# A change to a kernel

A Trainium2 kernel in Tile. Each change is traced through the code before it is run; then its result is given, and at the end why.

## The inputs

From the reference program:

~~~python
D_MODEL = 1024
BATCH = 1
SEQ = 256
DEPTH = 2
EPS = 1e-6
MLA_HEADS = 8
MLA_Q_LORA = 256
MLA_KV_LORA = 128
MLA_NOPE = 128
MLA_ROPE = 64
MLA_V = 128
MLA_QK = MLA_NOPE + MLA_ROPE
MLA_IN = MLA_Q_LORA + MLA_KV_LORA + MLA_ROPE
ROPE_THETA = 10000.0
Q_BLOCK = 128
MLSTM_HEADS = 8
MLSTM_V = D_MODEL // MLSTM_HEADS
MLSTM_QK = MLSTM_V // 2
MLSTM_QK_TOT = MLSTM_HEADS * MLSTM_QK
MLSTM_V_TOT = MLSTM_HEADS * MLSTM_V
MLSTM_IN = 2 * MLSTM_QK_TOT + MLSTM_V_TOT + D_MODEL + 2 * MLSTM_HEADS
MLSTM_CHUNK = 64
CONV_W = 4
GATE_CAP = 15.0
D_FF = 7 * D_MODEL // 2
N_EXPERTS = 8
TOP_K = 2
N_EVEN = (DEPTH + 1) // 2
N_ODD = DEPTH // 2
kernel_name = 'hybrid_mla_mlstm_moe_trunk'
~~~

The reference program's inputs, by name, type and shape:

~~~text
x: float32 [1, 256, 1024]
positions: int32 [1, 256]
norm_mix: float32 [2, 1024]
norm_ffn: float32 [2, 1024]
final_norm: float32 [1024]
mla_w_in: float32 [1, 1024, 448]
mla_q_norm: float32 [1, 256]
mla_w_qb: float32 [1, 256, 1536]
mla_kv_norm: float32 [1, 128]
mla_w_kvb: float32 [1, 128, 2048]
mla_w_out: float32 [1, 1024, 1024]
mlstm_w_in: float32 [1, 1024, 3088]
mlstm_conv_w: float32 [1, 4, 1024]
mlstm_conv_b: float32 [1, 1024]
mlstm_gate_b: float32 [1, 16]
mlstm_head_norm: float32 [1, 1024]
mlstm_w_out: float32 [1, 1024, 1024]
ffn_w_gate: float32 [1, 1024, 3584]
ffn_w_up: float32 [1, 1024, 3584]
ffn_w_down: float32 [1, 3584, 1024]
moe_router: float32 [1, 1024, 8]
moe_w_gate: float32 [1, 8, 1024, 3584]
moe_w_up: float32 [1, 8, 1024, 3584]
moe_w_down: float32 [1, 8, 3584, 1024]
~~~

## The kernel

This version passes the check below. Parts that the changes do not touch are left out, as marked.

~~~python
from contextlib import ExitStack
from functools import partial
import numpy as np
import concourse.bass as bass
import concourse.tile as tile
from concourse import mybir
from concourse.masks import make_identity
from concourse._compat import with_exitstack
F32 = mybir.dt.float32
F32R = mybir.dt.float32r
BF16 = mybir.dt.bfloat16
I32 = mybir.dt.int32
AF = mybir.ActivationFunctionType
OP = mybir.AluOpType
AX = mybir.AxisListType
P = 128
S = 256
NT = S // P
D = 1024
KB = D // P
EPS = 1e-6
HEADS = 8
Q_LORA, KV_LORA, NOPE, ROPE, VD = 256, 128, 128, 64, 128
QK = NOPE + ROPE
MLA_IN = Q_LORA + KV_LORA + ROPE
DFF = 3584
NCH = DFF // 512
NE = 8
MASKED = -1e30
SHIFT = 1000.0
TWO_PI = 6.283185307179586
NB_RAW = 9
NB_HI = 4
NB_LO = 4
AHEAD = 3
WARM1 = 8
WARM2 = 2
FIRST = 2
SECOND = 3
T_LAG = 2
START0 = 5
START1 = 1
START2 = 6
START3 = 2
START4 = 4
EARLY = (4, 0, 0), (4, 0, 1), (0, 0, 0), (0, 0, 1)
def _parts_of_two_pi():
    parts, rest = [], TWO_PI
    for bits in (8, 8, 8):
        m, e = np.frexp(rest)
        piece = float(np.ldexp(np.floor(m * 2**bits), e - bits))
        parts.append(piece)
        rest -= piece
    parts.append(float(np.float32(rest)))
    return parts
@with_exitstack
def trunk(ctx: ExitStack, tc: tile.TileContext, out, rope_inv, x, positions, norm_mix, norm_ffn,
          final_norm, mla_w_in, mla_q_norm, mla_w_qb, mla_kv_norm, mla_w_kvb, mla_w_out, mlstm_w_in,
          mlstm_conv_w, mlstm_conv_b, mlstm_gate_b, mlstm_head_norm, mlstm_w_out, ffn_w_gate,
          ffn_w_up, ffn_w_down, moe_router, moe_w_gate, moe_w_up, moe_w_down):
    nc = tc.nc
    one = ctx.enter_context(tc.tile_pool(name="one", bufs=1))
    weights = ctx.enter_context(tc.tile_pool(name="weights", bufs=1))
    big = ctx.enter_context(tc.tile_pool(name="big", bufs=1))
    work = ctx.enter_context(tc.tile_pool(name="work", bufs=2))
    psum = ctx.enter_context(tc.tile_pool(name="psum", bufs=1, space=bass.MemoryType.PSUM))
    count = [0]
    def uniq(name):
        count[0] += 1
        return f"{name}_{count[0]}"
    def const(shape, dtype, name):
        return one.tile(shape, dtype, name=name, tag=name)
    def bigt(shape, dtype, name):
        return big.tile(shape, dtype, name=uniq(name), tag="big", bufs=6)
    SHARED = {"lat": "hid", "qr": "act", "rope_u": "ye_hi", "rope_v": "ye_lo", "pr": "act", "pT": "hid",
              "conv": "hid", "qks": "act", "y": "hid",
              "pack0": "hT_hi", "pack1": "hT_lo", "pack2": "ye_hi", "pos_i": "oh", "pos_f": "oh", "ang": "ohT", "turns": "ohT",
              "rows": "hT_hi", "rb": "oh", "g_rows": "oh", "nM": "ye_hi", "gr": "ohT", "Mr": "ohT"}
    def tmp(shape, dtype, name):
        tag = SHARED.get(name, name)
        return work.tile(shape, dtype, name=uniq(name), tag=tag, bufs={"act": 3, "junk": 1}.get(tag, 2))
    def ps(tag, shape, dtype=F32):
        return psum.tile(shape, dtype, name=uniq("ps_" + tag), tag=tag, bufs=4)
    def load(src, shape, key=None):
        if key in early:
            return early.pop(key)
        n = int(np.prod(shape[1:]))
        t = weights.tile([P, 2048], F32, name=uniq("raw"), tag="raw", bufs=NB_RAW)
        v = t[:, :n]
        if len(shape) == 3:
            v = v.rearrange("p (k c) -> p k c", k=shape[1])
        nc.sync.dma_start(v, src)
        return v
    early = {}
    held = []
    def load_early(src, key):
        early[key] = bigt([P] + list(src.shape[1:]), F32, "early")
        nc.gpsimd.dma_start(early[key], src)
    class Stream:
        def __init__(self):
            self.items, self.ready, self.later, self.at = [], [], [], 0
        def piece(self, src, shape, use, after=None, key=None):
            raw = []
            def get(j):
                if not raw:
                    raw.append(load(src, shape, key))
                v = raw[0]
                return split(v[:, 2 * j:2 * j + 2] if shape[1] == 4 else v[:, j])
            self.items.append((lambda: get(0), lambda w: use(0, w), None))
            self.items.append((lambda: get(1), lambda w: use(1, w), after))
        def fill(self, upto):
            while len(self.ready) < upto and self.at + len(self.ready) < len(self.items):
                self.ready.append(self.items[self.at + len(self.ready)][0]())
        def soon(self, n, f):
            self.later.append([n, f])
        def run(self):
            while self.at < len(self.items):
                self.fill(AHEAD + 1)
                _, use, after = self.items[self.at]
                use(self.ready.pop(0))
                self.at += 1
                for entry in list(self.later):
                    entry[0] -= 1
                    if entry[0] == 0:
                        self.later.remove(entry)
                        entry[1]()
                if after:
                    after()
    def split(v, sub=nc.vector):
        shape = list(v.shape)
        n = int(np.prod(shape[1:]))
        hi = weights.tile([P, 1024], F32R, name=uniq("whi"), tag="whi", bufs=NB_HI)[:, :n]
        lo = weights.tile([P, 1024], F32R, name=uniq("wlo"), tag="wlo", bufs=NB_LO)[:, :n]
        if len(shape) == 3:
            hi = hi.rearrange("p (k c) -> p k c", k=shape[1])
            lo = lo.rearrange("p (k c) -> p k c", k=shape[1])
        with ExitStack() as order:
            if held:
                for ins in held.pop(0):
                    order.enter_context(tc.issue_after(ins))
            nc.scalar.copy(hi, v)
            if sub:
                sub.tensor_sub(lo, v, hi.bitcast(F32))
        return hi, lo
    def mm3(o, l, r, start, stop):
        nc.tensor.matmul(o, l[0], r[0], start=start, stop=False)
        nc.tensor.matmul(o, l[0], r[1], start=False, stop=False)
        nc.tensor.matmul(o, l[1], r[0], start=False, stop=stop)
    def cols(w):
        return w.rearrange("(k p) c -> p k c", p=P)
# ... lines 151 to 156 left out
    PACKS = [("pack0", [(norm_mix[0:1].rearrange("l (b p) -> (l b) p", p=P), 8)]),
             ("pack1", [(mla_q_norm.rearrange("l (b p) -> (l b) p", p=P), 2), (mla_kv_norm, 1)]),
             ("pack2", [(norm_ffn.rearrange("l (b p) -> (l b) p", p=P), 16),
                        (norm_mix[1:2].rearrange("l (b p) -> (l b) p", p=P), 8),
                        (mlstm_conv_w.rearrange("o w (b p) -> (o w b) p", p=P), 32),
                        (mlstm_conv_b.rearrange("o (b p) -> (o b) p", p=P), 8),
                        (mlstm_head_norm.rearrange("o (b p) -> (o b) p", p=P), 8)])]
    NCOL = 83
    COL_MIX0, COL_Q, COL_KV, COL_FFN, COL_MIX1, COL_CW, COL_CB, COL_HN = 0, 8, 10, 11, 27, 35, 67, 75
    packs = []
    def load_pack(i, queue):
        name, parts = PACKS[i]
        n = sum(rows for _, rows in parts)
        pack = tmp([n, P], F32, name)
        at_row = 0
        for src, rows in parts:
            queue.dma_start(pack[at_row:at_row + rows], src)
            at_row += rows
        packs.append((pack, n))
    load_pack(0, nc.scalar)
    pos_i = tmp([NT, P], I32, "pos_i")
    nc.gpsimd.dma_start(pos_i, positions.rearrange("o (b p) -> (o b) p", p=P))
    inv = const([P, ROPE // 2], F32, "inv")
    nc.scalar.dma_start(inv, rope_inv.to_broadcast([P, ROPE // 2]))
# ... lines 181 to 188 left out
    nc.sync.dma_start(raw_g, cols(mlstm_w_in[0])[:, :, 3072:3088])
    wr = const([P, KB, NE], F32, "wr")
    nc.sync.dma_start(wr, cols(moe_router[0]))
    filler = const([P, 512], BF16, "filler")
    nc.vector.memset(filler, 1.0)
    def keep_warm(n):
        p = ps("b", [P, 512])
        for _ in range(n):
            nc.tensor.matmul(p, filler[:, :P], filler, start=True, stop=True)
# ... lines 198 to 219 left out
    slots = const([P, S], F32, "slots")
    nc.gpsimd.iota(slots, pattern=[[1, S]], base=-int(SHIFT), channel_multiplier=0,
                   allow_small_or_imprecise_dtypes=True)
    earlier = const([P, NE, NE], F32, "earlier")
    nc.gpsimd.memset(earlier, 1.0)
    nc.gpsimd.affine_select(out=earlier, in_=earlier, compare_op=OP.is_gt, fill=0.0, base=0,
                            pattern=[[1, NE], [-1, NE]], channel_multiplier=0)
    R = 32 + HEADS
    gg = const([P, NT, R], F32, "gg")
# ... lines 229 to 234 left out
    def to_columns(i, c0):
        pack, n = packs[i]
        p = ps("b", [P, n])
        nc.tensor.transpose(p, pack, ident[:n, :n])
        nc.vector.tensor_copy(col[:, c0:c0 + n], p)
    def gain(i):
        return col[:, i:i + 1]
    def rsqrt_steps(ssq, scales, name):
        n = ssq.shape[1]
        v = tmp([P, n], F32, name + "_v")
        y = tmp([P, n], F32, name + "_y")
# ... lines 246 to 252 left out
        if n <= NT:
            steps.append(partial(nc.vector.tensor_scalar, v, v, -0.5, None, op0=OP.mult))
        for _ in range(3):
            if n <= NT:
# ... lines 257 to 265 left out
    def rsqrt(ssq, scales, name):
        y, steps = rsqrt_steps(ssq, scales, name)
        for step in steps:
            step()
        return y
    def square_sum(src, acc):
        junk = tmp([P, 1024], BF16, "junk")[:, :int(np.prod(src.shape[1:]))]
        nc.scalar.activation(junk, src, AF.Square, accum_out=acc)
    class Turned:
        def __init__(self, gain0):
            self.gain0, self.p = gain0, {}
        def turn(self, b, h):
            for k in range(4 * h, 4 * h + 4):
                if b == 0 and k % 2 == 0:
                    self.p[k // 2] = ps("a", [P, 2, S])
                nc.tensor.transpose(self.p[k // 2][:, k % 2, b * P:(b + 1) * P], xs[:, b, k * P:(k + 1) * P], ident)
        def parts(self, h):
            if h == 0:
                self.pair = bigt([P, KB, S], F32R, "xT_hi"), bigt([P, KB, S], F32R, "xT_lo")
            for k in (4 * h, 4 * h + 2, 4 * h + 1, 4 * h + 3):
                last = gain_split(self.pair[0][:, k:k + 1], self.pair[1][:, k:k + 1], self.p[k // 2][:, k % 2:k % 2 + 1],
                           self.gain0 + k)
            held[:] = [[(), last], [(), held[-1] if held else (), last, last]][h]
        def done(self, b, h):
            if h == 1:
                for bb in range(NT):
                    self.turn(bb, b)
                self.parts(b)
            if (b, h) == (1, 1):
                self.ssq = tmp([P, NT], F32, "turned_s")
                for bb in range(NT):
                    square_sum(xs[:, bb], self.ssq[:, bb:bb + 1])
        def rsqrt(self, name):
            return rsqrt(self.ssq, [(0, NT, D)], name)
    def gain_split(hi, lo, t, i):
        n = t.shape[1]
        for j in range(n):
            first = nc.scalar.activation(hi[:, j], t[:, j], AF.Copy, scale=gain(i + j))
            second = nc.vector.scalar_tensor_tensor(lo[:, j], t[:, j], gain(i + j), hi[:, j].bitcast(F32),
                                                    op0=OP.mult, op1=OP.subtract)
        return first.ins, second.ins
    def tok(pair, k, b):
        return pair[0][:, k, b * P:(b + 1) * P], pair[1][:, k, b * P:(b + 1) * P]
    def at(pair, *idx):
        return pair[0][idx], pair[1][idx]
    def add_to_x(p, b, h):
        nc.vector.tensor_add(xs[:, b, h * 512:(h + 1) * 512], p, xs[:, b, h * 512:(h + 1) * 512])
    def in_order():
        return tc.manual_schedule(engines={nc.tensor.engine, nc.vector.engine, nc.scalar.engine})
    class Out:
        def __init__(self, w, done=None):
            self.w, self.done = w, done
            self.acc = {(b, h): ps("b", [P, 512]) for b in range(NT) for h in range(2)}
        def rows(self, i, pair, then=None):
            raw = load(cols(self.w)[:, 2 * i:2 * i + 2], [P, 2, D])
            wps = [split(raw[:, kk]) for kk in range(2)]
# ... lines 322 to 334 left out
    def rope_steps(dst, src, cb, sb, n, on=nc.vector):
        H = ROPE // 2
        cb = cb[:, None, :].to_broadcast([P, n, H])
        sb = sb[:, None, :].to_broadcast([P, n, H])
        steps = []
        for half, cu, cv, op in ((slice(0, H), cb, sb, on.tensor_sub), (slice(H, ROPE), sb, cb, on.tensor_add)):
            u = tmp([P, HEADS, H], F32, "rope_u")[:, :n]
            v = tmp([P, HEADS, H], F32, "rope_v")[:, :n]
            steps += [partial(on.tensor_mul, u, src[:, :, :H], cu),
                      partial(on.tensor_mul, v, src[:, :, H:], cv),
                      partial(op, dst[:, :, half], u, v)]
        return steps
    def rope(*args):
        for f in rope_steps(*args):
            f()
    first = ExitStack()
    first.enter_context(in_order())
    to_columns(0, 0)
    pos_f = tmp([NT, P], F32, "pos_f")
    nc.vector.tensor_copy(pos_f, pos_i)
    posp = ps("b", [P, NT])
    pos = const([P, NT], F32, "pos")
    ssq = tmp([P, NT], F32, "mix0_s")
    x_p = [ps("a", [P, 2, S]) for _ in range(KB // 2)]
    for b in range(NT):
# ... lines 360 to 362 left out
        if b == 0:
            nc.tensor.transpose(posp, pos_f, ident[:NT, :NT])
            nc.vector.tensor_copy(pos, posp)
        keep_warm((START1, START2)[b])
    ang = tmp([P, NT, ROPE // 2], F32, "ang")
    turns = tmp([P, NT, ROPE // 2], F32, "turns")
    magic = 1.5 * 2.0**23
    sin = const([P, NT, ROPE // 2], F32, "sin")
    cos = const([P, NT, ROPE // 2], F32, "cos")
    steps = [partial(nc.vector.tensor_scalar, ang[:, b], inv, pos[:, b:b + 1], None, op0=OP.mult) for b in range(NT)]
    steps += [partial(nc.vector.tensor_scalar, turns, ang, 1.0 / TWO_PI, magic, op0=OP.mult, op1=OP.add),
             partial(nc.vector.tensor_scalar, turns, turns, magic, None, op0=OP.subtract)]
    for part in _parts_of_two_pi():
        steps.append(partial(nc.vector.scalar_tensor_tensor, ang, turns, -part, ang, op0=OP.mult, op1=OP.add))
    steps += [partial(nc.vector.tensor_scalar, ang, ang, TWO_PI / 2, -TWO_PI / 2, op0=OP.min, op1=OP.max),
              partial(nc.vector.scalar_tensor_tensor, turns, ang, -1.0, ang, op0=OP.mult, op1=OP.max)]
    rx, more = rsqrt_steps(ssq, [(0, NT, D)], "mix0")
    steps += more
    def step(n=1):
        for _ in range(min(n, len(steps))):
            steps.pop(0)()
    aT = bigt([P, KB, S], F32R, "xT_hi"), bigt([P, KB, S], F32R, "xT_lo")
    def x_block(k):
        gain_split(aT[0][:, k:k + 1], aT[1][:, k:k + 1], x_p[k // 2][:, k % 2:k % 2 + 1], COL_MIX0 + k)
        step(2)
# ... lines 388 to 390 left out
    def in_split(i, sub=nc.vector):
        w = split(raw_in[i // 2][:, 2 * (i % 2):2 * (i % 2) + 2], sub)
        step(2)
        return w
    def in_products(i, w, b):
        for l, r in ((0, 0), (1, 0), (0, 1)):
            for kk in range(2):
                k = 2 * i + kk
                nc.tensor.matmul(proj[b][:, :MLA_IN], aT[l][:, k, b * P:(b + 1) * P], w[r][:, kk],
                                 start=k + l + r == 0, stop=k == KB - 1 and r == 1)
    def q_split(k, half, sub=nc.vector):
        return split(raw_qb[k][:, half * 4 * QK:(half + 1) * 4 * QK], sub)
    QSUB = nc.gpsimd, nc.gpsimd
    w_in = [in_split(0)]
    x_block(4)
    w_in.append(in_split(1))
    for k in (6, 5, 7):
        x_block(k)
    for i in range(2, 4):
        w_in.append(in_split(i, nc.gpsimd if i == 3 else nc.vector))
    for b in range(NT):
        in_products(0, w_in[0], b)
    to_columns(1, 8)
    wq_first = [q_split(0, 0, QSUB[0])]
    step(len(steps))
    nc.scalar.activation(sin, ang, AF.Sin)
    nc.scalar.activation(cos, turns, AF.Sin, scale=-1.0, bias=half_pi)
    for b in range(NT):
        in_products(1, w_in[1], b)
    wq_first.append(q_split(1, 0, QSUB[1]))
    for b in range(NT):
        in_products(2, w_in[2], b)
# ... lines 423 to 426 left out
    def lat_squares(b):
        square_sum(proj[b][:, :Q_LORA], ssq[:, b:b + 1])
        square_sum(proj[b][:, Q_LORA:Q_LORA + KV_LORA], ssq[:, NT + b:NT + b + 1])
    lat_p = [ps("a", [P, 2, S]) for _ in range(2)]
    lats = []
    for b in range(NT):
        in_products(3, w_in[3], b)
        lat = tmp([P, 512], F32, "lat")
        lats.append(lat)
        (nc.vector.tensor_copy, nc.scalar.copy)[b](lat[:, :MLA_IN], proj[b][:, :MLA_IN])
        if b == 0:
            lat_squares(b)
    for b in range(NT):
        lat = lats[b]
        nc.vector.tensor_copy(lat[:, 448:], proj[b][:, 384:448])
        for k in range(3):
            nc.tensor.transpose(lat_p[k % 2][:, k // 2, b * P:(b + 1) * P], lat[:, k * P:(k + 1) * P], ident)
        keep_warm((START3, START4)[b])
    by_two = [P, 2, NT]
    ssq2 = ssq.rearrange("p (a b) -> p a b", b=NT)
    r, more = rsqrt_steps(ssq, [(0, NT, Q_LORA), (NT, 2 * NT, KV_LORA)], "lat")
    r2 = r.rearrange("p (a b) -> p a b", b=NT)
    steps += [partial(nc.vector.tensor_mul, ssq2, ssq2, rx2[:, None, :].to_broadcast(by_two))] + more
# ... lines 450 to 458 left out
    def lat_block(k):
        gain_split(cT_hi[:, k:k + 1], cT_lo[:, k:k + 1], lat_p[k % 2][:, k // 2:k // 2 + 1], COL_Q + k)
# ... lines 461 to 467 left out
    def q_rotary(wq4, b):
        p = ps("a", [P, 4, ROPE])
        for k in range(2):
            mm3(p, tok(cT, k, b), at(wq4[k], slice(None), slice(None), slice(NOPE, QK)), k == 0, k == 1)
        return p
    def by_head(wq):
        return [tuple(w.rearrange("p (h c) -> p h c", h=4) for w in wk) for wk in wq]
    qr_first = [q_rotary(by_head(wq_first), b) for b in range(NT)]
    rows = tmp([P, 2, S], F32, "rows")
    rows_p = ps("b", [P, 2, S])
    for a in range(2):
        for b in range(NT):
            nc.tensor.matmul(rows_p[:, a, b * P:(b + 1) * P], r[:, 2 * a + b:2 * a + b + 1].to_broadcast([P, P]), ident,
                             start=True, stop=True)
    nc.scalar.activation(rows[:, 0], rows_p[:, 0], AF.Copy, scale=scale)
    nc.scalar.copy(rows[:, 1], rows_p[:, 1])
    first.close()
    to_columns(2, 11)
    rq = rows[:, 0][:, None, :].to_broadcast([P, 2, S])
    rkv = rows[:, 1][:, None, :].to_broadcast([P, 2, S])
    rot = bigt([P, HEADS // 2 + 2, S], F32, "rot")
    qrT, krT = rot[:, :HEADS // 2], rot[:, HEADS // 2:]
    nc.gpsimd.memset(krT, 0.0)
    def rotary_key():
        kr_p = ps("b", [P, S])
        for b in range(NT):
            kr = tmp([P, 2, ROPE], F32, "kr")
            cx = tmp([P, 2, ROPE // 2], F32, "cx")
            for i, table in enumerate((cos, sin)):
                nc.vector.tensor_scalar(cx[:, i], table[:, b], rx[:, b:b + 1], None, op0=OP.mult)
            rope(kr, lats[b][:, 384:].rearrange("p (n c) -> p n c", n=2), cx[:, 0], cx[:, 1], 2)
            nc.tensor.transpose(kr_p[:, b * P:(b + 1) * P], kr, ident)
        nc.scalar.copy(krT[:ROPE, 0], kr_p[:ROPE])
        nc.scalar.copy(krT[ROPE:, 1], kr_p[ROPE:])
    vt = bigt([P, NT, D], F32, "vt")
    probs, outs = [], []
    def attend(h, pr, q, k):
        s = ps("b", [P, 3, P])
        sf = s.rearrange("p a c -> p (a c)")
# ... lines 507 to 514 left out
        for b in range(NT):
            blk = slice(b, 2 * b + 1)
            nc.vector.tensor_reduce(nm[:, b:b + 1], s[:, blk], axis=AX.XY, op=OP.max, negate=True)
            nc.scalar.activation(pr[:, blk], s[:, blk], AF.Exp, bias=nm[:, b:b + 1], accum_out=sm[:, b:b + 1])
        nc.vector.reciprocal(sm, sm)
        for b in range(NT):
            blk = slice(b, 2 * b + 1)
            nc.vector.tensor_scalar(pr[:, blk], pr[:, blk], sm[:, b:b + 1], None, op0=OP.mult)
    def heads_out(h2):
        o = ps("a", [P, 2, S])
        for j in range(2):
            h = 2 * h2 + j
            t = ps("a", [P, 3, P])
            for i in range(3):
                nc.tensor.transpose(t[:, i], probs[h][:, i], ident)
            pT = tmp([P, 3, P], F32, "pT")
            nc.vector.tensor_copy(pT, t)
            nc.tensor.matmul(o[:, j], vt[:, 0, h * VD:(h + 1) * VD], pT[:, 0:2], start=True, stop=False)
            nc.tensor.matmul(o[:, j, P:], vt[:, 1, h * VD:(h + 1) * VD], pT[:, 2], start=False, stop=True)
        hi = tmp([P, 2, S], F32R, "hT_hi")
        lo = tmp([P, 2, S], F32R, "hT_lo")
        nc.scalar.copy(hi, o)
        nc.vector.tensor_sub(lo, o, hi.bitcast(F32))
        return hi, lo
    for half in range(2):
# ... lines 540 to 545 left out
        for b in range(NT):
            p = q_rotary(wq4, b) if half else qr_first[b]
            qr = tmp([P, 4, ROPE], F32, "qr")
            rope(qr, p, cq[:, b, 0], cq[:, b, 1], 4)
            qrs.append(qr)
        for h in range(hs, hs + 4, 2):
            p = ps("a", [P, 2, S])
# ... lines 553 to 570 left out
        for b in range(NT):
# ... lines 572 to 574 left out
            nc.scalar.copy(qrT[:, 2 * half:2 * half + 2, b * P:(b + 1) * P], t)
        pr4 = bigt([P, 4, 3, P], F32, "pr")
        for h in range(hs, hs + 4):
            if half and h % 2 == 0:
                outs.append(heads_out(h // 2 - 2))
            probs.append(pr4[:, h - hs])
            attend(h, probs[h], qT[:, h - hs], kT[:, h - hs])
    x_ffn = Turned(COL_FFN)
    out_mla = Out(mla_w_out[0], x_ffn.done)
    for h2 in range(HEADS // 2):
        if h2 >= 2:
            outs.append(heads_out(h2))
        if h2:
            out_mla.rows(h2 - 1, outs[h2 - 1])
    with in_order():
        out_mla.rows(HEADS // 2 - 1, outs[-1])
    class Chunk:
        def __init__(self, aT, r, nb, wg, wu, wd, c, down, before):
            self.nb, self.wd, self.c, self.down = nb, wd, c, down
            self.hid = []
            act = []
            for which, w in enumerate((wg, wu)):
                p = [ps("a", [P, 512]) for _ in range(nb)]
                for i in range(2):
                    raw = load(cols(w)[:, 4 * i:4 * i + 4, c * 512:(c + 1) * 512], [P, 4, 512])
                    for k2 in range(2):
                        wp = split(raw[:, 2 * k2:2 * k2 + 2])
                        for b in range(nb):
                            for kk in range(2):
                                k = 4 * i + 2 * k2 + kk
                                mm3(p[b], tok(aT, k, b), at(wp, slice(None), kk), k == 0, k == KB - 1)
                for b in range(nb):
                    if which == 0:
                        a = tmp([P, 512], F32, "act")
                        nc.scalar.activation(a, p[b], AF.Silu, scale=r[:, b:b + 1])
                        act.append(a)
                    else:
                        hid = tmp([P, 512], F32, "hid")
                        nc.vector.scalar_tensor_tensor(hid, p[b], r[:, b:b + 1], act[b], op0=OP.mult, op1=OP.mult)
                        self.hid.append(hid)
                if which == 0 and before:
                    before.transposed()
        def transposed(self, tags=("hT_hi", "hT_lo")):
            self.parts = parts = []
            for b in range(self.nb):
                t = ps("a", [P, 4, P])
                for j in range(4):
                    nc.tensor.transpose(t[:, j], self.hid[b][:, j * P:(j + 1) * P], ident)
                hi = tmp([P, 4, P], F32R, tags[0])
                lo = tmp([P, 4, P], F32R, tags[1])
                nc.scalar.copy(hi, t)
                nc.vector.tensor_sub(lo, t, hi.bitcast(F32))
                parts.append((hi, lo))
        def finish(self, i):
            k = 4 * self.c + 2 * i
            raw = load(cols(self.wd)[:, k:k + 2], [P, 2, D])
            self.down(self.c, i, self.parts, [split(raw[:, kk]) for kk in range(2)])
    aT = x_ffn.pair
    r = x_ffn.rsqrt("ffn0")
    acc_ffn = {}
    x_mix = Turned(COL_MIX1)
    def dense_down(c, i, parts, wps):
        final = c == NCH - 1 and i == 1
        order = [(kk, h, b) for kk in range(2) for h in range(2) for b in range(NT)]
        if final:
            order.sort(key=lambda o: o[1:])
        for kk, h, b in order:
            first = c == 0 and i + kk == 0
            if first:
                acc_ffn[b, h] = ps("b", [P, 512])
            mm3(acc_ffn[b, h], at(parts[b], slice(None), 2 * i + kk),
                at(wps[kk], slice(None), slice(h * 512, h * 512 + 512)), first, final and kk == 1)
            if final and kk == 1:
                add_to_x(acc_ffn[b, h], b, h)
                x_mix.done(b, h)
    last = None
    for c in range(NCH):
        ch = Chunk(aT, r, NT, ffn_w_gate[0], ffn_w_up[0], ffn_w_down[0], c, dense_down, last)
        if last:
            last.finish(0)
            if c == NCH - 1:
                ch.transposed(("ye_hi", "ye_lo"))
            last.finish(1)
        last = ch
    last.finish(0)
    with in_order():
        last.finish(1)
    aT = x_mix.pair
    w1 = mlstm_w_in[0]
    wg = weights.tile([P, KB, 2, 2 * HEADS], F32R, name=uniq("whi"), tag="whi", bufs=NB_HI)
    nc.scalar.copy(wg[:, :, 0], raw_g)
    nc.vector.tensor_sub(wg[:, :, 1], raw_g, wg[:, :, 0].bitcast(F32))
    qk = bigt([P, KB, S], F32, "qk")
    def by_channel(piece):
        p2 = [ps("a", [P, 2, S]) for _ in range(2)]
        for i in range(2):
            raw = load(cols(w1)[:, 4 * i:4 * i + 4, piece * 512:(piece + 1) * 512], [P, 4, 512])
            for k2 in range(2):
                wp = split(raw[:, 2 * k2:2 * k2 + 2])
                for j in range(4):
                    for kk in range(2):
                        k = 4 * i + 2 * k2 + kk
                        mm3(p2[j // 2][:, j % 2], at(wp, slice(None), kk, slice(j * P, (j + 1) * P)),
                            at(aT, slice(None), k), k == 0 and j % 2 == 0, k == KB - 1 and j % 2 == 1)
        return p2
    def convolved(c, p):
        src = tmp([P, S], F32, "qks")
        nc.vector.tensor_mul(src, p, rb)
        cv = tmp([P, S], F32, "conv")
        nc.scalar.activation(cv, src, AF.Identity, scale=gain(COL_CW + 3 * 8 + c), bias=gain(COL_CB + c))
        on = nc.vector
        for d in range(1, 4):
            on.scalar_tensor_tensor(cv[:, d:], src[:, :S - d], gain(COL_CW + (3 - d) * 8 + c), cv[:, d:],
                                    op0=OP.mult, op1=OP.add)
        nc.scalar.activation(qk[:, c], cv, AF.Silu)
    pq = by_channel(0)
    rx = x_mix.rsqrt("mix1")
    rb_p = ps("b", [P, S])
    for b in range(NT):
        nc.tensor.matmul(rb_p[:, b * P:(b + 1) * P], rx[:, b:b + 1].to_broadcast([P, P]), ident, start=True, stop=True)
    rb = tmp([P, S], F32, "rb")
    nc.scalar.copy(rb, rb_p)
    G = 2 * HEADS
    rows_p = ps("b", [2 * G, S])
    for k in range(KB):
        for n in range(2):
            nc.tensor.matmul(rows_p, wg[:, k].rearrange("p a c -> p (a c)"), aT[n][:, k],
                             start=k + n == 0, stop=k == KB - 1 and n == 1)
    g_rows = tmp([2 * G, S], F32, "g_rows")
    nc.vector.tensor_copy(g_rows, rows_p)
    gl = const([P, NT, G], F32, "gl")
    gates_p = ps("b", [P, NT, 2, G])
    for b in range(NT):
        nc.tensor.transpose(gates_p[:, b].rearrange("p a c -> p (a c)"), g_rows[:, b * P:(b + 1) * P], ident[:2 * G, :2 * G])
    nc.vector.tensor_copy(gl, gates_p[:, :, 0])
    nc.vector.tensor_add(gl, gl, gates_p[:, :, 1])
    for b in range(NT):
        nc.vector.scalar_tensor_tensor(gl[:, b], gl[:, b], rx[:, b:b + 1], gate_b, op0=OP.mult, op1=OP.add)
    nc.scalar.activation(gl, gl, AF.Tanh, scale=1.0 / 15.0)
    nc.vector.tensor_scalar(gl, gl, 15.0, None, op0=OP.mult)
    lf = const([P, NT, HEADS], F32, "lf")
    nc.scalar.activation(lf, gl[:, :, HEADS:], AF.Exp, scale=-1.0)
    nc.scalar.activation(lf, lf, AF.Ln, bias=1.0)
    Fp = ps("b", [P, NT, HEADS])
    nc.tensor.matmul(Fp[:, 0], upto, lf[:, 0], start=True, stop=True)
    nc.tensor.matmul(Fp[:, 1], ones, lf[:, 0], start=True, stop=False)
    nc.tensor.matmul(Fp[:, 1], upto, lf[:, 1], start=False, stop=True)
# ... lines 722 to 726 left out
    for b in range(NT):
        nc.tensor.transpose(gp[:, b * P:(b + 1) * P], gg[:, b], ident)
    gr = tmp([R, S], F32, "gr")
    nc.vector.tensor_copy(gr, gp)
    Mr = tmp([R, S], F32, "Mr")
    nc.vector.tensor_tensor_scan(Mr, gr, gr, 0.0, op0=OP.max, op1=OP.max)
    nM = tmp([R, 3, P], F32R, "nM")
    for blocks, src in ((slice(0, 2), Mr), (slice(2, 3), Mr[:, P:])):
        n = src.shape[1] // P
        src = src.rearrange("p (a c) -> p a c", a=n)
        nc.vector.tensor_scalar(nM[:, blocks], src, -1.0, None, op0=OP.mult)
        nc.vector.scalar_tensor_tensor(nM[32:, blocks], src[32:], -1.0, nM[32:, blocks].bitcast(F32),
                                       op0=OP.mult, op1=OP.subtract)
    Mp = ps("b", [P, NT, HEADS])
    for b in range(NT):
        nc.tensor.transpose(Mp[:, b], Mr[:HEADS, b * P:(b + 1) * P], ident[:HEADS, :HEADS])
    floor = const([P, NT, HEADS], F32, "floor")
    nc.vector.tensor_sub(floor, nF, Mp)
# ... lines 745 to 747 left out
    def by_token(c0):
        pv = [ps("a", [P, 512]) for _ in range(NT)]
        for i in range(2):
            raw = load(cols(w1)[:, 4 * i:4 * i + 4, c0:c0 + 512], [P, 4, 512])
            for k2 in range(2):
                wp = split(raw[:, 2 * k2:2 * k2 + 2])
                for b in range(NT):
                    for kk in range(2):
                        k = 4 * i + 2 * k2 + kk
                        mm3(pv[b], tok(aT, k, b), at(wp, slice(None), kk), k == 0, k == KB - 1)
        return pv
    vx = bigt([P, NT, HEADS, VD + 1], F32, "vx")
    nc.gpsimd.memset(vx[:, :, :, VD:], 1.0)
    for piece in range(2):
        pv = by_token(1024 + piece * 512)
        if piece == 0:
            for c in range(4):
                convolved(4 + c, pq[c // 2][:, c % 2])
        else:
            nc.scalar.activation(floor, floor, AF.Exp)
        for b in range(NT):
            nc.scalar.activation(vx[:, b, 4 * piece:4 * piece + 4, :VD], pv[b].rearrange("p (h c) -> p h c", h=4),
                                 AF.Copy, scale=rx[:, b:b + 1])
    wts = [bigt([P, 4, 3, P], F32, "wts") for _ in range(2)]
    for h in range(HEADS):
        e = ps("b", [P, 3, P])
        ef = e.rearrange("p a c -> p (a c)")
        nc.tensor.matmul(ef, identb, masks.rearrange("p a c -> p (a c)"), start=True, stop=False)
        nc.tensor.matmul(ef, pick[:, h:h + 1].to_broadcast([R, P]), nM.rearrange("p a c -> p (a c)"),
                         start=False, stop=True)
        ex = tmp([P, 3, P], F32, "pr")
        nc.scalar.activation(ex[:, 0:2], e[:, 0:2], AF.Exp, bias=gg[:, 0, h:h + 1])
        nc.scalar.activation(ex[:, 2], e[:, 2], AF.Exp, bias=gg[:, 1, h:h + 1])
        s = ps("b", [P, 3, P])
        part = slice((h % 2) * 64, (h % 2) * 64 + 64)
        qh, kh = qk[part, h // 2], qk[part, 4 + h // 2]
        nc.tensor.matmul(s[:, 0:2], kh[:, :P], qh, start=True, stop=True)
        nc.tensor.matmul(s[:, 2], kh[:, P:], qh[:, P:], start=True, stop=True)
        nc.vector.scalar_tensor_tensor(wts[h // 4][:, h % 4], s, 0.125, ex, op0=OP.mult, op1=OP.mult)
    hm = []
    den = tmp([P, NT * HEADS], F32, "den")
    hsq = tmp([P, NT * HEADS], F32, "hsq")
    for h in range(HEADS):
        wt = wts[h // 4][:, h % 4]
        n = ps("b", [P, NT, VD + 1])
        nc.tensor.matmul(n[:, 0], wt[:, 0], vx[:, 0, h], start=True, stop=True)
        nc.tensor.matmul(n[:, 1], wt[:, 1], vx[:, 0, h], start=True, stop=False)
        nc.tensor.matmul(n[:, 1], wt[:, 2], vx[:, 1, h], start=False, stop=True)
        dh = den[:, 2 * h:2 * h + 2]
        nc.vector.scalar_tensor_tensor(dh, n[:, :, VD], -1.0, floor[:, :, h], op0=OP.mult, op1=OP.max)
        nc.vector.tensor_tensor(dh, n[:, :, VD], dh, op=OP.max)
        for b in range(NT):
            square_sum(n[:, b, :VD], hsq[:, 2 * h + b:2 * h + b + 1])
        hm.append(wt[:, 0:2])
        nc.vector.tensor_copy(hm[h], n[:, :, :VD])
    nc.vector.reciprocal(den, den)
    nc.vector.tensor_mul(hsq, hsq, den)
    nc.vector.tensor_mul(hsq, hsq, den)
    r = rsqrt(hsq, [(0, NT * HEADS, VD)], "head")
    nc.vector.tensor_mul(r, r, den)
    og = bigt([P, NT, D], F32, "og")
    for piece in range(2):
        pv = by_token(2048 + piece * 512)
        for b in range(NT):
            nc.scalar.activation(og[:, b, piece * 512:(piece + 1) * 512], pv[b], AF.Sigmoid, scale=rx[:, b:b + 1])
    for e, c, i in EARLY[:3]:
        load_early(cols(moe_w_down[0, e])[:, 4 * c + 2 * i:4 * c + 2 * i + 2], (e, c, i))
    xT = {}
    x_gain = bigt([P, NT, D], F32, "x_gain")
    ssq_h = const([P, 2, NT], F32, "ssq_h")
    lg = const([P, NT, NE], F32, "lg")
    lg_p = []
    gt = const([P, NT, NE, NE], F32, "gt")
    eq = const([P, NT, NE, NE], F32, "eq")
    rank = const([P, NT, NE], F32, "rank")
    sel = const([P, NT, NE], BF16, "sel")
    slot = const([P, NT, NE], F32, "slot")
    gains = []
    for h in range(2):
        gains.append(tmp([P, 512], F32, ("ye_hi", "ye_lo")[h]))
        nc.gpsimd.dma_start(gains[h], norm_ffn[1:2, h * 512:(h + 1) * 512].to_broadcast([P, 512]))
    def times_gain(b, h):
        part = slice(h * 512, (h + 1) * 512)
        nc.vector.tensor_mul(x_gain[:, b, part], xs[:, b, part], gains[h])
    def square(b, h):
        square_sum(xs[:, b, h * 512:(h + 1) * 512], ssq_h[:, h, b:b + 1])
    def transposed(b, h):
        t = ps("a", [P, 4, P])
        for j in range(4):
            nc.tensor.transpose(t[:, j], xs[:, b, (4 * h + j) * P:(4 * h + j + 1) * P], ident)
        xT[b, h] = tmp([P, 4, P], F32, "hid" if b and h else "act")
        nc.scalar.copy(xT[b, h], t)
    def logits(b, h):
        if not h:
            lg_p.append(ps("a", [P, NE]))
        for j in range(4):
            k = 4 * h + j
            nc.tensor.matmul(lg_p[b], xT[b, h][:, j], wr[:, k], start=k == 0, stop=k == KB - 1)
    def compare(b):
        full = [P, NE, NE]
        other = lg[:, b][:, None, :].to_broadcast(full)
        mine = lg[:, b][:, :, None].to_broadcast(full)
        nc.vector.tensor_copy(lg[:, b], lg_p[b])
        nc.vector.tensor_tensor(gt[:, b], other, mine, op=OP.is_gt)
        nc.vector.tensor_tensor(eq[:, b], other, mine, op=OP.is_equal)
        nc.vector.tensor_mul(eq[:, b], eq[:, b], earlier)
    def to_router(b, h):
        if h == 0:
            square(b, h)
            times_gain(b, h)
        elif b == 0:
            transposed(0, 0)
            transposed(1, 0)
            square(0, 1)
        else:
            transposed(0, 1)
            logits(0, 0)
            transposed(1, 1)
            logits(1, 0)
            logits(0, 1)
            times_gain(0, 1)
            times_gain(1, 1)
            square(1, 1)
            logits(1, 1)
    nc.vector.tensor_mul(wr, wr, col[:, COL_FFN + KB:COL_FFN + 2 * KB][:, :, None].to_broadcast([P, KB, NE]))
    out_mlstm = Out(mlstm_w_out[0], to_router)
    before = None
    for h2 in range(HEADS // 2):
        t = ps("a", [P, 2, S])
        y = tmp([P, 2, NT, VD], F32, "y")
        for j in range(2):
            h = 2 * h2 + j
            for b in range(NT):
                nc.vector.scalar_tensor_tensor(y[:, j, b], hm[h][:, b], r[:, 2 * h + b:2 * h + b + 1],
                                               og[:, b, h * VD:(h + 1) * VD], op0=OP.mult, op1=OP.mult)
                nc.tensor.transpose(t[:, j, b * P:(b + 1) * P], y[:, j, b], ident)
        hi = tmp([P, 2, S], F32R, "hT_hi")
        lo = tmp([P, 2, S], F32R, "hT_lo")
        gain_split(hi, lo, t, COL_HN + 2 * h2)
        if before:
            out_mlstm.rows(h2 - 1, before)
        before = hi, lo
    tokens, act, hid, hT, acc, frow = {}, {}, {}, {}, {}, []
    def expert_chunk(e, c):
        chunk = slice(c * 512, (c + 1) * 512)
        for w, after in ((moe_w_gate, gated), (moe_w_up, upped)):
            p = []
            for i in range(2):
                moe.piece(cols(w[0, e])[:, 4 * i:4 * i + 4, chunk], [P, 4, 512], partial(inner, e, i, p),
                          partial(after, e, c, p) if i else None)
    def inner(e, i, p, j, w):
        if i + j == 0:
            p.append(ps("a", [P, 512]))
        xg = tokens[e][0]
        for kk in range(2):
            k = 4 * i + 2 * j + kk
            mm3(p[0], (xg[:, 0, k], xg[:, 1, k]), at(w, slice(None), kk), k == 0, k == KB - 1)
    def gated(e, c, p):
        act[e, c] = tmp([P, 512], F32, "act")
        nc.scalar.activation(act[e, c], p[0], AF.Silu, scale=tokens[e][2])
        if c == 3 and e + 1 < NE:
            oh = one_hot(e + 1, 0)
            pair = bigt([P, 2, KB, P], F32R, "xg")
            for k4 in range(2):
                moe.soon(2 + 2 * k4, partial(gather, oh, pair, k4))
            moe.soon(6, lambda: tokens.update({e + 1: (pair, by_slot(oh, F32R), scales(oh))}))
        elif c == 3:
            frow.append(bigt([P, D], F32, "frow"))
            nc.gpsimd.dma_start(frow[0], final_norm[None, :].to_broadcast([P, D]))
    def upped(e, c, p):
        h = tmp([P, 512], F32, "hid")
        nc.vector.scalar_tensor_tensor(h, p[0], tokens[e][2], act.pop((e, c)), op0=OP.mult, op1=OP.mult)
        def transposed():
            t = ps("a", [P, 4, P])
            for j in range(4):
                nc.tensor.transpose(t[:, j], h[:, j * P:(j + 1) * P], ident)
            hi = tmp([P, 4, P], F32R, "hT_hi")
            lo = tmp([P, 4, P], F32R, "hT_lo")
            nc.scalar.copy(hi, t)
            nc.vector.tensor_sub(lo, t, hi.bitcast(F32))
            hT[e, c] = hi, lo
        moe.soon(T_LAG, transposed)
    def expert_down(e, c):
        for i in range(2):
            moe.piece(cols(moe_w_down[0, e])[:, 4 * c + 2 * i:4 * c + 2 * i + 2], [P, 2, D], partial(outer, e, c, i),
                      partial(summed, e) if i and c == NCH - 1 else None, (e, c, i))
    def outer(e, c, i, j, w):
        k = 2 * i + j
        for h in range(2):
            if c + k == 0:
                acc[h] = ps("b", [P, 512])
            mm3(acc[h], at(hT[e, c], slice(None), k), at(w, slice(None), slice(h * 512, h * 512 + 512)),
                c + k == 0, c == NCH - 1 and k == 3)
    def summed(e):
        ye = []
        for h in range(2):
            hi = tmp([P, 512], F32R, "ye_hi")
            nc.scalar.copy(hi, acc[h])
            ye.append([hi])
        for h in range(2):
            lo = tmp([P, 512], F32R, "ye_lo")
            nc.vector.tensor_sub(lo, acc[h], ye[h][0].bitcast(F32))
            ye[h].append(lo)
        for h in range(2):
            for b in range(NT):
                if e + 1 < NE:
                    moe.soon(1 + h, partial(scatter, e, h, b, ye[h]))
                else:
                    scatter(e, b, h, ye[b])
    def scatter(e, h, b, ye):
        ohT = tokens[e][1]
        p = ps("b", [P, 512])
        for n, part in enumerate(ye):
            nc.tensor.matmul(p, ohT[:, b * P:(b + 1) * P], part, start=n == 0, stop=n == 1)
        xo = xs[:, b, h * 512:(h + 1) * 512]
        nc.vector.scalar_tensor_tensor(xo, p, cw[:, b, e:e + 1], xo, op0=OP.mult, op1=OP.add)
    moe = Stream()
    for e in range(NE):
        for c in range(NCH):
            expert_chunk(e, c)
            if e + c:
                expert_down(*((e, c - 1) if c else (e - 1, NCH - 1)))
    expert_down(NE - 1, NCH - 1)
    for e, c, i in EARLY[3:]:
        load_early(cols(moe_w_down[0, e])[:, 4 * c + 2 * i:4 * c + 2 * i + 2], (e, c, i))
    region = ExitStack()
    region.enter_context(in_order())
    out_mlstm.rows(HEADS // 2 - 1, before, partial(moe.fill, FIRST))
    keep_warm(WARM1)
    for b in range(NT):
        compare(b)
    nc.vector.tensor_add(gt, gt, eq)
    nc.vector.tensor_reduce(rank, gt, axis=AX.X, op=OP.add)
    nc.vector.tensor_scalar(sel, rank, 2.0, None, op0=OP.is_lt)
    pp = ps("a", [P, 3, NE])
    nc.tensor.matmul(pp[:, 0], beforeb, sel[:, 0], start=True, stop=True)
    nc.tensor.matmul(pp[:, 1], onesb, sel[:, 0], start=True, stop=False)
# ... lines 985 to 988 left out
    nc.vector.scalar_tensor_tensor(slot, sel, -SHIFT, pp[:, 0:2], op0=OP.mult, op1=OP.add)
    is1 = const([P, NT, NE], F32, "is1")
    is2 = const([P, NT, NE], F32, "is2")
    top = const([P, 2, NT], F32, "top")
    tt = const([P, NT, NE], F32, "tt")
    cw = const([P, NT, NE], F32, "cw")
    most = const([P, 1], F32, "most")
    over = const([1, 1], I32, "over")
    def two_best():
        nc.vector.tensor_scalar(is2, rank, 1.0, None, op0=OP.is_equal)
        nc.vector.tensor_reduce(top[:, 0], lg, axis=AX.X, op=OP.max)
        nc.vector.tensor_mul(tt, lg, is2)
        nc.vector.tensor_reduce(most, pp[:, 2], axis=AX.X, op=OP.max)
        nc.vector.tensor_reduce(top[:, 1], tt, axis=AX.X, op=OP.add)
    def their_weights():
        nc.vector.tensor_sub(top[:, 1], top[:, 1], top[:, 0])
        nc.vector.tensor_scalar(is1, rank, 0.0, None, op0=OP.is_equal)
        nc.vector.tensor_scalar(over, most[0:1], float(P), None, op0=OP.is_gt)
        nc.vector.tensor_mul(top[:, 1], top[:, 1], r)
        nc.scalar.activation(top[:, 0], top[:, 1], AF.Sigmoid, scale=-1.0)
        nc.scalar.activation(top[:, 1], top[:, 1], AF.Sigmoid)
    def combine_weights():
        for b in range(NT):
            nc.vector.tensor_scalar(cw[:, b], is1[:, b], top[:, 0, b:b + 1], None, op0=OP.mult)
        for b in range(NT):
            nc.vector.scalar_tensor_tensor(cw[:, b], is2[:, b], top[:, 1, b:b + 1], cw[:, b], op0=OP.mult, op1=OP.add)
    def one_hot(e, base):
        oh = tmp([P, NT, P], F32, "oh")
        for b in range(NT):
            nc.vector.tensor_scalar(oh[:, b], slots[:, base:base + P], slot[:, b, e:e + 1], None, op0=OP.is_equal)
        return oh
    def by_slot(oh, dtype):
        ohT = tmp([P, S], dtype, "ohT")
        t = ps("a", [P, S])
        for b in range(NT):
            nc.tensor.transpose(t[:, b * P:(b + 1) * P], oh[:, b], ident)
        nc.scalar.copy(ohT, t)
        return ohT
    def scales(oh):
        p = ps("a", [P, 1])
        for b in range(NT):
            nc.tensor.matmul(p, oh[:, b], r[:, b:b + 1], start=b == 0, stop=b == NT - 1)
        scale = tmp([P, 1], F32, "scale")
        nc.vector.tensor_copy(scale, p)
        return scale
    def gathered(oh, k4):
        t = ps("a", [P, 4, P])
        for b in range(NT):
            for j in range(4):
                k = 4 * k4 + j
                nc.tensor.matmul(t[:, j], x_gain[:, b, k * P:(k + 1) * P], oh[:, b],
                                 start=b + j == 0, stop=b == NT - 1 and j == 3)
        return t
    def gather(oh, pair, k4):
        t = gathered(oh, k4)
        hi, lo = pair[:, 0, 4 * k4:4 * k4 + 4], pair[:, 1, 4 * k4:4 * k4 + 4]
        nc.scalar.copy(hi, t)
        nc.vector.tensor_sub(lo, t, hi.bitcast(F32))
    oh = one_hot(0, 0)
    ssq = tmp([P, NT], F32, "moe_s")
    nc.vector.tensor_add(ssq, ssq_h[:, 0], ssq_h[:, 1])
# ... lines 1050 to 1052 left out
    for k4 in range(2):
        gather(oh, pair, k4)
    tokens[0] = pair, by_slot(oh, F32R), scales(oh)
    moe.soon(1, two_best)
    moe.soon(2, their_weights)
# ... lines 1058 to 1062 left out
    with tc.If(rv > 0):
        for e in range(NE):
            oh = one_hot(e, P)
            ohT, scale = by_slot(oh, F32), scales(oh)
            for k4 in range(2):
                nc.vector.tensor_copy(xg[:, 4 * k4:4 * k4 + 4], gathered(oh, k4))
            acc = [ps("b", [P, 512]) for _ in range(2)]
            for c in range(NCH):
                gu = []
                for w in (moe_w_gate[0, e], moe_w_up[0, e]):
                    p = ps("a", [P, 512])
                    for i in range(2):
                        raw = load(cols(w)[:, 4 * i:4 * i + 4, c * 512:(c + 1) * 512], [P, 4, 512])
                        for kk in range(4):
                            nc.tensor.matmul(p, xg[:, 4 * i + kk], raw[:, kk], start=i + kk == 0, stop=i + kk == 4)
                    gu.append(p)
                a = tmp([P, 512], F32, "act")
                nc.scalar.activation(a, gu[0], AF.Silu, scale=scale)
                hid = tmp([P, 512], F32, "hid")
                nc.vector.scalar_tensor_tensor(hid, gu[1], scale, a, op0=OP.mult, op1=OP.mult)
                t = ps("a", [P, 4, P])
                for j in range(4):
                    nc.tensor.transpose(t[:, j], hid[:, j * P:(j + 1) * P], ident)
                hT = tmp([P, 4, P], F32, "hT_hi")
                nc.vector.tensor_copy(hT, t)
                for i in range(2):
# ... lines 1089 to 1094 left out
            for h in range(2):
                ye = tmp([P, 512], F32, "ye_hi")
                nc.scalar.copy(ye, acc[h])
                for b in range(NT):
                    p = ps("a", [P, 512])
                    nc.tensor.matmul(p, ohT[:, b * P:(b + 1) * P], ye, start=True, stop=True)
                    xo = xs[:, b, h * 512:(h + 1) * 512]
                    nc.vector.scalar_tensor_tensor(xo, p, cw[:, b, e:e + 1], xo, op0=OP.mult, op1=OP.add)
# ... lines 1103 to 1117 left out
_INS = ["x", "positions", "norm_mix", "norm_ffn", "final_norm", "mla_w_in", "mla_q_norm", "mla_w_qb",
# ... lines 1119 to 1121 left out
def kernel(**inputs):
# ... lines 1123 to 1128 left out
    args = {"rope_inv": nc.dram_tensor("rope_inv_dram", inv.shape, F32, kind="ExternalInput").ap()}
    for name in _INS:
        a = np.ascontiguousarray(inputs[name])
        arrays[f"{name}_dram"] = a
        args[name] = nc.dram_tensor(f"{name}_dram", a.shape, mybir.dt.from_np(a.dtype), kind="ExternalInput").ap()
    args["out"] = nc.dram_tensor("out_dram", (1, S, D), F32, kind="ExternalOutput").ap()
    with tile.TileContext(nc) as tc:
        trunk(tc, **args)
    r = run(nc, [arrays], core_ids=[0])
    return r.results[0]["out_dram"]
~~~

## The check

Each version is built for the chip and then run in the instruction-level simulator with its race detector on. The run must end, and the outputs must be finite and agree with the reference within bounds. A version can fail by a data race, a semaphore race, a deadlock, NaN or inf, wrong values, a read of memory that it has not written, or a refusal by the build. The simulator fills memory that was never written with NaN and refuses most reads of bytes that still belong to an earlier tile. Tile gives a tile its slot at its first write; tiles of one tag take their slots in the order in which the code first writes them, while other ready work may be reordered; a deadlock over slots is found when the kernel is built.

## Change 1, to the kernel above

~~~diff
--- before.py
+++ after.py
@@ -29,6 +29,7 @@
 MASKED = -1e30
 SHIFT = 1000.0
 TWO_PI = 6.283185307179586
+JUNK = "hid"
 NB_RAW = 9
 NB_HI = 4
 NB_LO = 4
@@ -43,7 +44,7 @@
 START2 = 6
 START3 = 2
 START4 = 4
-EARLY = (4, 0, 0), (4, 0, 1), (0, 0, 0), (0, 0, 1)
+EARLY = (4, 0, 0), (4, 0, 1), (0, 1, 1), (6, 0, 0)
 def _parts_of_two_pi():
     parts, rest = [], TWO_PI
     for bits in (8, 8, 8):
@@ -72,13 +73,13 @@
         return one.tile(shape, dtype, name=name, tag=name)
     def bigt(shape, dtype, name):
         return big.tile(shape, dtype, name=uniq(name), tag="big", bufs=6)
-    SHARED = {"lat": "hid", "qr": "act", "rope_u": "ye_hi", "rope_v": "ye_lo", "pr": "act", "pT": "hid",
+    SHARED = {"lat": "hid", "qr": "act", "rope_u": "hT_hi", "rope_v": "hT_lo", "pr": "act", "pT": "hid",
               "conv": "hid", "qks": "act", "y": "hid",
-              "pack0": "hT_hi", "pack1": "hT_lo", "pack2": "ye_hi", "pos_i": "oh", "pos_f": "oh", "ang": "ohT", "turns": "ohT",
-              "rows": "hT_hi", "rb": "oh", "g_rows": "oh", "nM": "ye_hi", "gr": "ohT", "Mr": "ohT"}
+              "pack0": "hT_hi", "pack1": "hT_lo", "pack2": "hT_hi", "pos_i": "oh", "pos_f": "oh", "ang": "ohT", "turns": "ohT",
+              "junk": JUNK, "ye_hi": "hT_hi", "ye_lo": "hT_lo", "gt": "oh", "eq": "ohT", "rows": "hT_hi", "rb": "oh", "g_rows": "oh", "nM": "hT_hi", "gr": "ohT", "Mr": "ohT"}
     def tmp(shape, dtype, name):
         tag = SHARED.get(name, name)
-        return work.tile(shape, dtype, name=uniq(name), tag=tag, bufs={"act": 3, "junk": 1}.get(tag, 2))
+        return work.tile(shape, dtype, name=uniq(name), tag=tag, bufs={"act": 3, "hT_hi": 3, "hT_lo": 3}.get(tag, 2))
     def ps(tag, shape, dtype=F32):
         return psum.tile(shape, dtype, name=uniq("ps_" + tag), tag=tag, bufs=4)
     def load(src, shape, key=None):
@@ -653,7 +654,7 @@
         if last:
             last.finish(0)
             if c == NCH - 1:
-                ch.transposed(("ye_hi", "ye_lo"))
+                ch.transposed(("hT_hi", "hT_lo"))
             last.finish(1)
         last = ch
     last.finish(0)
@@ -817,14 +818,14 @@
     ssq_h = const([P, 2, NT], F32, "ssq_h")
     lg = const([P, NT, NE], F32, "lg")
     lg_p = []
-    gt = const([P, NT, NE, NE], F32, "gt")
-    eq = const([P, NT, NE, NE], F32, "eq")
+    gt = tmp([P, NT, NE, NE], F32, "gt")
+    eq = tmp([P, NT, NE, NE], F32, "eq")
     rank = const([P, NT, NE], F32, "rank")
     sel = const([P, NT, NE], BF16, "sel")
     slot = const([P, NT, NE], F32, "slot")
     gains = []
     for h in range(2):
-        gains.append(tmp([P, 512], F32, ("ye_hi", "ye_lo")[h]))
+        gains.append(tmp([P, 512], F32, ("hT_hi", "hT_lo")[h]))
         nc.gpsimd.dma_start(gains[h], norm_ffn[1:2, h * 512:(h + 1) * 512].to_broadcast([P, 512]))
     def times_gain(b, h):
         part = slice(h * 512, (h + 1) * 512)
~~~

### Trace

**Step 1, the hunks.**
- `JUNK = "hid"`: a new name, used only inside `SHARED`.
- `EARLY`: entries 2 and 3 become (0,1,1) and (6,0,0). This touches the "big" tag (6 slots) and the keys in `early`.
- `SHARED`: `rope_u`, `pack2`, `nM` and `ye_hi` move to tag hT_hi; `rope_v` and `ye_lo` move to hT_lo; `junk` moves to hid; `gt` goes to oh and `eq` to ohT.
- `bufs`: hT_hi and hT_lo get 3, junk's own single slot is gone, hid keeps the default of 2.
- `ch.transposed(("hT_hi", "hT_lo"))`: the last dense chunk uses the same tags as the others.
- `gt`, `eq`: const becomes tmp.
- `gains`: tags hT_hi and hT_lo.

**Step 2, EARLY.** Are the six "big" slots still enough? In the expert phase the first writes are (4,0,0), (4,0,1), (0,1,1), x_gain, (6,0,0), then the pair of expert 0: six live tiles. The pair of expert 1 is made in `gated` at e=0, c=3. By then `expert_down(0, 1)`, queued right after `expert_chunk(0, 2)`, has consumed (0,1,1), so one slot is free. In a middle trip, the pair for e=3 made during e=2 takes the slot of pair 1, last read in chunk (1,6). From then on there are three early tiles, x_gain and two pairs: six. At the end frow comes after experts 4 and 6 have consumed their tiles. The key reaches `load(src, shape, key)` lazily, after both `load_early` calls. The shapes are [P,2,D] in both places. This closes.

**Step 3, the tags of expert outputs.** At `summed(e)`, which hT_hi tiles are live? The queue runs chunk (e+1,0), then the four items of `expert_down(e, 6)`. `moe.soon(T_LAG, transposed)` with T_LAG=2 writes hT(e+1,0) after the second of those items, beside hT(e,6): two. `summed` is the `after` of the fourth item, so every read of hT(e,6) has been emitted. Two ye_hi tiles plus hT(e+1,0) make three. The scatters are due after items 1 and 2 of the next chunk, before hT(e+1,1) is written. Three slots hold, and hT_lo behaves the same.

**Step 4, `ch.transposed` at c=6.** Chunk 5's parts hold two hT_hi slots, because `last.finish(1)` still has to read them. The call then writes two more tiles, four against three. The copy for b=1 must wait for the matmuls of `last.finish(1)`, which come later in the code. That code lies outside `with in_order():`, so ready work may overtake. `finish(1)` needs raw, whi and wlo tiles and the existing `acc_ffn`, none of which depends on the waiting copy. There is no cycle in the printed lines; the risk stays small.

**Step 5, gains, nM and the packs.** `gains[0]` keeps one hT_hi slot until the last `times_gain(b, 0)`. In the mlstm output loop `before` and `hi` take two more: three, and `rows(h2 - 1, before)` frees one per trip. nM is dead after the eight heads. pack0 is read at once by `to_columns(0, 0)`, pack2 right after `first.close()`, and `rows` keeps one slot during the attention while the rope temporaries rotate through the rest. `heads_out` is fully printed where it writes: outs 0 and 1 hold two slots, and `rows(0)` is emitted before `heads_out(2)`. Nothing cycles here.

**Step 6, gt and eq.** gt is 2·8·8·4 = 512 bytes per partition, inside oh's 2·128·4 = 1024; eq likewise fits ohT. Both are last read at `nc.vector.tensor_add(gt, gt, eq)` and the `tensor_reduce`, before `one_hot(0, 0)` and `by_slot`. rb and g_rows are consumed earlier. This closes.

**Step 7, junk in hid.** junk is 1024 bf16 = 2048 bytes, the same as [P,512] fp32. Who else holds hid? `"lat": "hid"`. In the loop over b with `in_products(3, w_in[3], b)`, trip b=0 writes lat0 (slot 1), then `if b == 0: lat_squares(b)` makes two junk tiles, both able to use slot 2 in turn. Trip b=1 writes lat1 and takes slot 2. Now both slots are held by lat0 and lat1.

When are they freed? Their last reader is `rope(kr, lats[b][:, 384:]...)` in `rotary_key`, defined after `first.close()`. So both stay live to the end of the manually ordered region.

Is another junk tile written in between? `lat_squares` fills `ssq[:, b:b + 1]` and `ssq[:, NT + b:...]`. The printed call covers b=0 only, yet `rsqrt_steps(ssq, [(0, NT, Q_LORA), (NT, 2 * NT, KV_LORA)], "lat")` takes both token blocks. The printed transposes loop contains no such call, so the filling of block 1 must be in lines 450 to 458 or 461 to 467, which are left out. The helper takes b as its argument, so a second call for b=1 is the natural reading, but it is inferred.

**Step 8, following that call.** `square_sum` asks for a junk tile, whose first write is an ACTIVATE on ScalarE. hid has no free slot; lat0 must be released first. That needs the VectorE work of `rotary_key`, emitted after the region. Within the region, `nc.tensor.matmul(rows_p[:, a, ...], r[:, ...]...)` needs `r`, which needs ssq of block 1, which needs this ACTIVATE. `nc.scalar.copy(rows[:, 1], rows_p[:, 1])` stands behind it too. The later readers on VectorE write `rope_u`, a hT_hi tile that the code first writes after `rows`, and `rows` needs `r`, so they cannot overtake the region's rsqrt steps, which wait for the squares. The cycle is: junk waits for lat0's release, the release waits for `rotary_key`, and `rotary_key` waits through `rope_u` for `rows`, which needs the squares that write junk. In the earlier version junk had a tag of its own and met no such wait.

**Step 9, the other junk uses.** The mix0 squares come before any lat. In `Turned.done` the hid tiles of chunk 6 have already been transposed. In the mlstm heads the conv tiles are finished. In `to_router`, xT[1,1] in hid is one slot and junk the other. None of these needs a third slot.

**Step 10, weighing.** The sizes shrink overall, and the Trainium skill gives no memory rule that the new tags break. The one serious fault is step 7's third tile in a two-slot tag inside the ordered region. It is certain on every schedule if the squares of block 1 are taken through `lat_squares`, which only left-out lines can show. Step 4's four tiles against three point to the same kind of failure, but are resolvable. The forecast is a deadlock over slots, found at the build.

Verdict before the run: it deadlocks (chance of passing: 17 in 100).

### Result

The version deadlocked.

~~~text
DeadlockException: Deadlock detected!
Tile junk_61_374 (needed by I-375, InstActivation from kernel.py::274) is waiting for a slot of tag 'hid' of pool 'work' (bufs=2); all of that tag's slots are held by lat_51_334, lat_54_346.
Tile ps_a_84_469 (needed by I-470, InstMatmult from kernel.py::147) is waiting for a slot of tag 'a' of pool 'psum' (bufs=4); all of that tag's slots are held by ps_a_49_326, ps_a_65_403, ps_a_66_410, ps_a_83_455.
Tile raw_235_1148 (needed by I-1149, InstDMACopy from kernel.py::93) is waiting for a slot of tag 'raw' of pool 'weights' (bufs=9); all of that tag's slots are held by raw_173_825, raw_185_880, raw_197_935, raw_202_971, raw_221_1074, raw_226_1108, raw_6_91, raw_7_93, raw_8_95.
If the tiles on a line above must be live at the same time, raise bufs= for their tag or give some of them another tag.
  line 1136, in kernel: with tile.TileContext(nc) as tc:
~~~

## Trying a fix

Steps 7 and 8 found it: junk_61_374 (I-375, line 274) waits for tag 'hid' with bufs=2, while lat_51_334 and lat_54_346 hold both slots until `rotary_key`. The repair gives junk a tag free of those tiles, without restoring a slot of its own.

~~~diff
--- before.py
+++ after.py
@@ -30,5 +30,5 @@
 SHIFT = 1000.0
 TWO_PI = 6.283185307179586
-JUNK = "hid"
+JUNK = "act"
 NB_RAW = 9
 NB_HI = 4
~~~

No printed `act` tile is written before `first.close()`, so junk can rotate there without waiting for `lat`. Its 2048 bytes equal a [P,512] F32 tile, so nothing grows. The tightest place is `to_router`: two xT tiles and the junk fill three slots, but the junk ends before xT[0,1] is copied, and `logits(0, 0)` precedes `square(1, 1)`. The remaining risks are left-out lines and step 4's four tiles on three slots, which `last.finish(1)` can release. Chance of passing: 84 in 100.

The patched version passed the check.

The patched version passed, so the build finds no deadlock, step 4's four tiles on three slots included; it was not run on a chip. The patch cures the fault and keeps the change: junk still has no slot of its own. It gives up some freedom in `act`, where `square(1, 1)` must now find a slot left by an xT tile or an earlier junk. Uses of junk in left-out lines were not counted beforehand. The printed code shows no other place to mend.

## Why change 1 failed

A tile waits at its first write until a slot of its tag is released; the message states this. If the releasing readers must themselves wait for that write, through data or through the order in which tiles of one tag are first written, no schedule exists. Before the change, `junk` had a tag and one slot of its own, and its next use needed only the end of the previous square, never a reader of `lat`.

On a chip. The build stops while the instructions are being ordered, so no program exists and nothing reaches a chip.

The trace in hindsight. Steps 7 and 8 decided it. The call for block 1 was inferred from left-out lines; the message shows that a later `junk` tile exists, though not its block.

Step 4 kept a small doubt over its four tiles on three slots. The patched version has the same lines with three slots and builds, so that doubt is settled.

Step 2 lists `x_gain` before (6,0,0). In the code, `load_early` writes (6,0,0) before the last call of `out_mlstm.rows`, and the only printed writes to `x_gain` are in `times_gain`, which `to_router` calls. When `rows` calls `to_router` is in left-out lines, but the final sums exist only in that last call, so `x_gain` is written after (6,0,0). The count of six does not change, and the patched version has the same `EARLY` and passes. Step 9 surveyed the other uses only against `hid`, so a move to `act` needed a survey of its own.

To carry over. When a scratch tile is moved onto a tag shared with longer-lived tiles, count the tag's slots at each write of the scratch, and check whether the readers that free the other tiles must themselves wait for that write, through data or through an order that the code fixes.
